# A change to a kernel

A Trainium2 kernel in raw Bass. Each change is traced through the code before it is run; then its result is given, and at the end why.

## The inputs

From the reference program:

~~~python
D_MODEL = 1024
BATCH = 1
SEQ = 256
DEPTH = 2
GRID_W = 64
CTX_LEN = 256
ROPE_THETA = 10000.0
NORM_EPS = 1e-6
NEG_INF = -1e30
BLOCK = 128
WINDOW = 128
A_HEADS = 8
A_KV_HEADS = 2
A_HEAD_DIM = 64
B_HEADS = 4
B_QK_DIM = 64
B_V_DIM = 2 * B_QK_DIM
A_Q_W = A_HEADS * A_HEAD_DIM
A_KV_W = A_KV_HEADS * A_HEAD_DIM
B_QK_W = B_HEADS * 2 * B_QK_DIM
B_V_W = B_HEADS * B_V_DIM
AB_Q_W = A_Q_W + B_QK_W
AB_IN_W = AB_Q_W + 2 * A_KV_W + B_QK_W + B_V_W
AB_OUT_W = A_Q_W + B_V_W
C_HEADS = 16
C_Q_LORA = 384
C_KV_LORA = 256
C_NOPE = 64
C_ROPE = 32
C_V = 64
C_IN_W = C_Q_LORA + C_KV_LORA + C_ROPE
C_OUT_W = C_HEADS * C_V
FFN_HIDDEN = ((8 * D_MODEL + 3 * 256 - 1) // (3 * 256)) * 256
N_EVEN = (DEPTH + 1) // 2
N_ODD = DEPTH // 2
F32 = jnp.float32
DEPTH_2 = 1
HGRN_HEADS = 4
HGRN_DK = 128
HGRN_DV = 128
HGRN_WIDTH = HGRN_HEADS * HGRN_DK
HGRN_CHUNK = 64
SGU_GROUPS = 4
SGU_CHUNK = 128
SGU_WIDTH = 512
SGU_GROUP_DIM = SGU_WIDTH // SGU_GROUPS
N_EXPERTS = 16
EXPERT_FF = 2048
def setup_inputs(seed=0):
    out = dict(first_inputs(seed))
    for name, value in second_inputs(seed + 1).items():
        if name != "x":
            out[name + "_2"] = value
    return out
def setup_inputs(seed=0):
    import zlib
    import numpy as np
    out = dict(_drawn_inputs(seed))
    spreads = {}
    factors = {'ab_sink': 8.0,
     'diff_lambda': 2.82,
     'diff_subln_g': 2.972,
     'mla_q_norm_g': 8.0,
     'mla_kv_norm_g': 3.647,
     'ctx_2': 6.524,
     'c_ctx_2': 8.0,
     'ada_b_2': 2.875,
     'norm_mix_w_2': 3.489,
     'norm_ffn_w_2': 3.742,
     'hgrn_lb_logits_2': 8.0,
     'hgrn_norm_w_2': 8.0,
     'sgu_norm_w_2': 6.056,
     'sgu_b_2': 6.521}
    for name, (base, spread) in spreads.items():
        noise = np.random.default_rng([zlib.crc32(name.encode()), seed]).standard_normal(out[name].shape)
        drawn = base * np.exp(spread * noise) if base else spread * noise
        out[name] = jnp.asarray(drawn.astype(out[name].dtype))
    for name, factor in factors.items():
        out[name] = (out[name] * factor).astype(out[name].dtype)
    return out
~~~

## The kernel

This version passes the check below. Parts that the changes do not touch are left out, as marked.

~~~python
import math
from contextlib import ExitStack
import concourse.bass as bass
import numpy as np
from concourse import mybir
ALU = mybir.AluOpType
ACT = mybir.ActivationFunctionType
F32 = mybir.dt.float32
U8 = mybir.dt.uint8
AX_X = mybir.AxisListType.X
P = 128
D = 1024
# ... lines 13 to 26 left out
LAM_INIT = 0.8 - 0.6 * math.exp(0.0)
# ... lines 28 to 30 left out
NE, EF, CAP = 16, 2048, 32
# ... lines 32 to 34 left out
BANKS = 8
TURN = 7
SMALL = 16 * 2
# ... lines 38 to 50 stand in the diff
               ("ada_b2", 48), ("norm_g", 64), ("norm_mix", 8), ("norm_ffn", 8),
               ("final", 8), ("subln", 1), ("q_norm", 3), ("kv_norm", 2), ("lb", 16), ("hgrn_norm", 4)):
    VT[_n] = _at
    _at += _w
VT_W = _at
def tables():
    f = np.zeros((P, TAB_W), np.float32)
    def put(name, a):
        o, w = FT[name]
        f[:a.shape[0], o:o + a.shape[1]] = a
    put("ident", np.eye(P, dtype=np.float32))
    put("ones", np.ones((P, P), np.float32))
# ... lines 63 to 77 left out
    put("cos_ab", np.concatenate([c, c]))
    put("sin_ab", np.concatenate([s, s]))
    put("perm_ab", np.kron(np.eye(2, dtype=np.float32), p))
    c, s, p = rope(ROPE)
    put("cos_c", np.concatenate([np.ones((NOPE, TX), np.float32), c]))
    put("sin_c", np.concatenate([np.zeros((NOPE, TX), np.float32), s]))
    pc = np.zeros((CQK, CQK), np.float32)
    pc[NOPE:, NOPE:] = p
    put("perm_c", pc)
# ... lines 87 to 89 left out
    put("window", np.concatenate([win[:P], win[P:]], 1))
    bef = (k < q).astype(np.float32)
    put("before", np.concatenate([bef[:P], bef[P:]], 1))
    put("slot", np.tile(np.arange(CAP, dtype=np.float32), (P, 1)))
    put("eps", np.full((P, 1), EPS, np.float32))
# ... lines 95 to 103 left out
MASK_W = (2 * len(LEVELS) + 1) * P
def vector_rows(a):
    flat = np.zeros((3 * P, P), np.float32)
    for name, v in (("ada_b0", a["ada_b"][0]), ("ada_b1", a["ada_b"][1]), ("c", a["c"]), ("c_ctx", a["c_ctx"]),
                    ("c_2", a["c_2"]), ("c_ctx_2", a["c_ctx_2"]), ("ada_b2", a["ada_b_2"]), ("norm_g", a["norm_g"]),
                    ("norm_mix", a["norm_mix_w_2"]), ("norm_ffn", a["norm_ffn_w_2"]), ("final", a["final_norm_w_2"]),
                    ("subln", a["diff_subln_g"]), ("q_norm", a["mla_q_norm_g"]), ("kv_norm", a["mla_kv_norm_g"]),
# ... lines 111 to 116 left out
        self.sem, self.planned = sem, 0
# ... lines 118 to 121 left out
def build(nc, A, tab_f, tab_m, vrows, out, last=99):
    es = ExitStack()
    with es:
        def sb(name, shape, dt=F32):
            return es.enter_context(nc.sbuf_tensor(name, shape, dt))
        def sem(name):
            return es.enter_context(nc.semaphore(name))
# ... lines 129 to 132 left out
        FTAB = sb("FTAB", [P, FT_W])
        MASK = sb("MASK", [P, MASK_W], U8)
        VEC = sb("VEC", [P, 3 * P])
        MOD = sb("MOD", [P, 3, 48, 2])
        AMP = sb("AMP", [P, 3, 2, KD, 2])
        GATE = sb("GATE", [P, 2, 2, KD, 2])
        RS = sb("RS", [P, T2])
        SC = sb("SC", [P, KD, 2, 32])
        ST = sb("ST", [P, 2, 8])
        SINK = sb("SINK", [P, AH])
        LAM = sb("LAM", [P, 8])
        LB = sb("LB", [P, 6, 8])
        SGS = sb("SGS", [P, 16])
        RTR = sb("RTR", [P, 72])
        ps = es.enter_context(nc.psum_tensor("ps", [P, BANKS, 512], F32))
        def ft(name, n=None, p=P):
            o, w = FT[name]
            return FTAB[0:p, o:o + (n or w)]
        def vec(name, i=0, n=1):
            return VEC[:, VT[name] + i:VT[name] + i + n]
        ident, ones = ft("ident"), ft("ones")
# ... lines 154 to 160 left out
        small_loaded = sem("small_loaded")
# ... lines 162 to 167 left out
        cond_ready = sem("cond_ready")
# ... lines 169 to 182 left out
        ctx_loaded = sem("ctx_loaded")
# ... lines 184 to 187 left out
        x_loaded = sem("x_loaded")
# ... lines 189 to 208 left out
            job_at[label] = len(jobs)
            jobs.append(dmas)
        def rows(w, r0, r1, c0, c1):
# ... lines 212 to 220 stand in the diff
            w13, w2 = A["ffn_w13"][l], A["ffn_w2"][l]
            for i in range(KF // 2):
                def dst(half):
                    return lambda s: ring[:, s, :].rearrange("p (k g n) -> p k g n", k=KD, g=2)[:, :, half, :]
                job(("w13", l, i), *((dst(h), w13[:, h * FFN + i * 256:h * FFN + (i + 1) * 256]
                                      .rearrange("(k p) n -> p k n", p=P)) for h in range(2)))
# ... lines 227 to 235 stand in the diff
            job(("ab_out", i), rows(A["ab_w_out"][0], 0, D, i * 512, (i + 1) * 512))
        ffn_jobs(0)
        mw = A["mla_w_in"][0]
        job("mla_q", rows(mw, 0, D, 0, QL))
        job("mla_kv", rows(mw, 0, D, QL, QL + KVL + ROPE))
        for i in range(2):
            job(("wq_b", i), rows(A["mla_wq_b"][0], 0, QL, i * 768, (i + 1) * 768))
        job("wkv_b", rows(A["mla_wkv_b"][0], 0, KVL, 0, 2048))
        for i in range(2):
            job(("mla_out", i), rows(A["mla_w_out"][0], 0, D, i * 512, (i + 1) * 512))
        ffn_jobs(1)
        for i in range(11):
            c = [512, 1024, 1536, 0, 2048, 2560, 3072, 3584, 4096, 4608, 5120][i]
            job(("in2", i), rows(A["w_in_2"][0], 0, D, c, c + 512))
        job("branch_a", rows(A["w_branch_a_2"][0], 0, 512, 0, D))
        job("branch_b", rows(A["w_branch_b_2"][0], 0, 512, 0, D))
        for i in range(2):
            job(("out2", i), rows(A["w_out_2"][0], 0, D, i * 512, (i + 1) * 512))
# ... lines 254 to 256 left out
        for j, dmas in enumerate(jobs):
# ... lines 258 to 261 left out
        def take(pe, key, fixed=False):
            b = BANKS - 1 if fixed else sum(n for n in takes[:TURN]) % TURN
            use = takes[b]
            takes[b] += 1
            place[key] = (b, use + 1)
            if use:
                pe.wait_ge(bank_free[b], use)
            return b
# ... lines 270 to 291 left out
        def pe_dense(pe, key, w, col, H_, T, K=KD, M=P, pre=None):
            b = take(pe, key)
# ... lines 294 to 298 left out
        class Chain:
            def __init__(self, eng, own):
                self.eng, self.own, self.n = eng, own, 0
            def step(self, ins):
                self.n += 1
                ins.then_inc(self.own, 1)
                self.eng.wait_ge(self.own, self.n)
            def mark(self, ins, sig, value):
                s = sig.sem if isinstance(sig, Signal) else sig
                ins.then_inc(s, 1)
                self.eng.wait_ge(s, value)
            def free(self, ins, key):
                b, use = place[key]
                ins.then_inc(bank_free[b], 1)
                self.eng.wait_ge(bank_free[b], use)
# ... lines 314 to 319 stand in the diff
                b = take(pe, ("vec", i))
                nc.tensor.transpose(ps[:, b, 0:P], VROW[:, i, :], ident).then_inc(bank_full[b], 1)
        def dve_vectors(c):
            c.step(V.memset(SC[:], 0.0))
# ... lines 324 to 329 stand in the diff
                c.step(V.reduce_sum(LAM[:, i:i + 1], LV[:, 2 * i, :], axis=AX_X))
            l0 = vec("lb", 0, 16).rearrange("p (d t h) -> p d t h", d=2, t=2)
# ... lines 332 to 351 stand in the diff
            c.step(V.tensor_scalar(LB[:, 5, :], LB[:, 0, :], -1.0, 1.0, ALU.mult, ALU.add))
        ADA = ar(9728, 3, 512)
# ... lines 354 to 360 stand in the diff
                k = 2 * i + kk
                for j in range(4):
                    mm(ps[32 * j:32 * j + 32, b, :], SC[:, k, l // 2, :], w[:, kk, j * 512:(j + 1) * 512],
                       k == 0, k == 7, b if k == 7 and j == 3 else None)
            used()
        def pe_ada_turn(pe, l, g):
            b = take(pe, ("adaT", l, g))
            freed(pe, ("ada", l, g))
            for i in range(4):
                m = nc.tensor.transpose(ps[:, b, i * P:(i + 1) * P], ADA[:, g, i * P:(i + 1) * P], ident)
            m.then_inc(bank_full[b], 1)
        def dve_ada_rows(c, l, g):
            b = full_of(c.eng, ("ada", l, g))
            c.free(V.tensor_copy(ADA[:, g, :], ps[:, b, :]), ("ada", l, g))
        def dve_ada_turned(c, l, g):
            b = full_of(c.eng, ("adaT", l, g))
# ... lines 377 to 405 stand in the diff
                pe_ada_turn(pe, 1 + G // 3, G % 3)
            if i % 2 and n < 24:
                pe_ada_job(pe, 1 + n // 12, n % 12)
        def dve_ada_beside(c, i):
            G = (i - 8) // 8
            if i % 8 == 0 and 0 <= G < 6:
                dve_ada_rows(c, 1 + G // 3, G % 3)
            G = (i - 10) // 8
# ... lines 414 to 423 stand in the diff
            for k in range(KD):
                b = full_of(c.eng, (name, k))
                c.free(V.tensor_copy(X[:, k, t0:t0 + T], ps[:, b, 0:T]), (name, k))
        def act_squares(c, base, chunks, src, sq, wait):
            for k in range(chunks):
                wait(c.eng, k)
                c.mark(S.activation(sq(k), src(k), ACT.Square), squares_ready, base + k + 1)
        def pe_sums(pe, key, chunks, sq, T, wait):
            b = take(pe, key)
            for k in range(chunks):
                wait(pe, k)
                mm(ps[:, b, 0:T], ones, sq(k), k == 0, k == chunks - 1, b if k == chunks - 1 else None)
        def act_rstd(c, key, base, width, T, dst):
            b = full_of(c.eng, key)
            c.free(S.activation(dst, ps[:, b, 0:T], ACT.Ln, scale=1.0 / width, bias=ft("eps")), key)
            c.mark(S.activation(dst, dst, ACT.Exp, scale=-0.5), rstd_ready, base + 1)
        class Pre:
# ... lines 441 to 448 left out
            def act(self, c, wait):
                act_squares(c, self.sq, KD, lambda k: X[:, k, 0:self.T], self.squares, wait)
                act_rstd(c, ("sum", self.name), self.rs, D, self.T, RS[:, 0:self.T])
                for k in range(KD):
                    for h in range(self.halves):
# ... lines 454 to 456 left out
                        c.mark(S.activation(H[:, k, t], H[:, k, t], ACT.Identity,
                                              bias=MOD[:, self.l, 24 * self.w + k, h:h + 1]), h_ready, self.h + n + 1)
            def pe(self, pe):
                pe_sums(pe, ("sum", self.name), KD, self.squares, self.T,
                        lambda e, k: e.wait_ge(squares_ready.sem, self.sq + k + 1))
            def ready(self, pe):
                pe.wait_ge(h_ready.sem, self.h + KD * self.halves)
            def dve(self, c):
                c.eng.wait_ge(rstd_ready.sem, self.rs + 1)
                for k in range(KD):
                    for h in range(self.halves):
                        t = slice(h * TX, (h + 1) * TX)
                        c.mark(V.scalar_tensor_tensor(out=H[:, k, t], in0=X[:, k, t],
                                                        scalar=AMP[:, self.l, self.w, k, h:h + 1], in1=RS[:, t],
                                                        op0=ALU.mult, op1=ALU.mult),
                                 scaled_ready, self.sc + k * self.halves + h + 1)
        class Post:
# ... lines 474 to 483 left out
            def pe(self, pe):
                pe_sums(pe, ("sum", self.name), KD, self.SQ, self.T, lambda e, k: freed(e, (self.name, k)))
            def dve(self, c):
                c.eng.wait_ge(rstd_ready.sem, self.rs + 1)
                for k in range(KD):
# ... lines 489 to 493 left out
                    c.mark(V.tensor_tensor(X[:, k, 0:self.T], X[:, k, 0:self.T], self.Y(k), ALU.add),
                             x_ready, self.x + k + 1)
        PR = ar(12288, 2, 2, 512)
# ... lines 497 to 501 left out
        class Attention:
# ... lines 503 to 506 left out
            def pe_scores(self, pe, i):
                u = self.units[i]
                for m, (q, k) in enumerate(u.maps):
                    b = take(pe, ("s", u.key, m))
                    mm(ps[:, b, 0:u.nk], q, k, True, True, b)
            def pe(self, pe):
                n = len(self.units)
                for i in range(min(3, n)):
                    self.pe_scores(pe, i)
                for i, u in enumerate(self.units):
                    kc = u.nk // P
                    b = take(pe, ("t", u.key))
                    pe.wait_ge(probs_ready.sem, self.prob + i + 1)
                    for j in range(kc):
                        m = nc.tensor.transpose(ps[:, b, j * P:(j + 1) * P], PR[:, i % 2, 0, j * P:(j + 1) * P], ident)
                    m.then_inc(bank_full[b], 1)
                    if i + 3 < n:
                        self.pe_scores(pe, i + 3)
                    b = take(pe, ("o", u.key))
                    freed(pe, ("t", u.key))
                    o = u.out[0]
                    for j in range(kc):
                        mm(ps[o:o + u.dv, b, 0:P], u.vals[j], PT[:, i % 2, j, :], j == 0, j == kc - 1,
                           b if j == kc - 1 else None)
                    if self.pe_beside:
                        self.pe_beside(pe, i)
            def dve_stats(self, c, i):
                u = self.units[i]
                st = ST[:, i % 2, :]
                for m in range(len(u.maps)):
                    b = full_of(c.eng, ("s", u.key, m))
                    if u.mask is not None:
                        c.step(V.tensor_tensor(ps[:, b, 0:TX], ps[:, b, 0:TX], u.mask, ALU.add))
                    c.step(V.reduce_max(st[:, m:m + 1], ps[:, b, 0:u.nk], axis=AX_X))
                n = len(u.maps)
                if u.sink is not None:
                    c.step(V.tensor_scalar(st[:, 0:1], st[:, 0:1], u.scale, u.sink, ALU.mult, ALU.max))
                    ins = V.tensor_scalar(st[:, 2:3], st[:, 0:1], -1.0, None, ALU.mult)
                else:
                    ins = V.tensor_scalar(st[:, 2:2 + n], st[:, 0:n], -u.scale, None, ALU.mult)
                c.mark(ins, stat_ready, self.stat + i + 1)
            def act_exp(self, c, i):
# ... lines 549 to 553 left out
                if u.sink is not None:
                    c.step(S.activation(st[:, 5:6], u.sink, ACT.Exp, bias=st[:, 2:3]))
                for m in range(len(u.maps)):
                    b = place[("s", u.key, m)][0]
                    c.free(S.activation(PR[:, i % 2, m, 0:u.nk], ps[:, b, 0:u.nk], ACT.Exp, bias=st[:, 2 + m:3 + m],
                                        scale=u.scale, accum_out=st[:, 6 + m:7 + m]), ("s", u.key, m))
            def act(self, c):
# ... lines 561 to 563 left out
                for i, u in enumerate(self.units):
# ... lines 565 to 571 left out
            def dve_probs(self, c, i):
# ... lines 573 to 577 left out
                if u.sink is not None:
                    c.step(V.tensor_tensor(st[:, 6:7], st[:, 6:7], st[:, 5:6], ALU.add))
                c.step(V.reciprocal(st[:, 3:3 + n], st[:, 6:6 + n]))
                p0 = PR[:, i % 2, 0, 0:u.nk]
                ins = V.tensor_scalar(p0, p0, st[:, 3:4], None, ALU.mult)
                if n == 2:
                    c.step(ins)
                    c.step(V.tensor_tensor(st[:, 4:5], st[:, 4:5], LAM[:, 6:7], ALU.mult))
                    ins = V.scalar_tensor_tensor(out=p0, in0=PR[:, i % 2, 1, 0:u.nk], scalar=st[:, 4:5], in1=p0,
                                                 op0=ALU.mult, op1=ALU.add)
                c.mark(ins, probs_ready, self.prob + i + 1)
# ... lines 589 to 621 left out
        def act_ffn(c, l, T):
            for j in range(KF):
# ... lines 624 to 626 left out
                c.free(S.activation(TG[:, j % 2, 0:T], ps[:, b, 0:T], ACT.Silu), ("g", l, j))
# ... lines 628 to 636 left out
        TMP = ar(15104, TX)
        AB_CHUNKS = ([(0, j, j) for j in range(4)] + [(1, j, 6 + j) for j in range(4)] + [(2, 0, 4)]
                     + [(3, j, 10 + j) for j in range(4)])
# ... lines 640 to 645 stand in the diff
                freed(pe, ("qk", cq))
                mm(ps[:, b, 0:TX], ft("perm_ab"), QK[:, cq, 0:TX], True, True, b)
            for jb in range(5):
                n = AB_COLS[jb][1] - AB_COLS[jb][0]
                w = weights(pe, ("ab_in", jb))[:, 0:KD * n].rearrange("p (k n) -> p k n", k=KD)
                for jj, col, cq in AB_CHUNKS:
                    if jj == jb:
# ... lines 653 to 659 left out
                if jb in (2, 4):
                    for t in range(4):
                        b = take(pe, ("v", jb, t))
                        width, c0 = (P, P) if jb == 2 else (512, 0)
                        for k in range(KD):
                            mm(ps[:, b, 0:width], H[:, k, t * P:(t + 1) * P], w[:, k, c0:c0 + width], k == 0,
                               k == KD - 1, b if k == KD - 1 else None)
                if jb in (2, 3):
# ... lines 668 to 673 stand in the diff
                    if jj == jb and cq != 4:
                        b = full_of(c.eng, ("qk", cq))
                        c.free(S.activation(QK[:, cq, :], ps[:, b, :], ACT.Copy), ("qk", cq))
                if jb in (2, 4):
                    for t in range(4):
                        b = full_of(c.eng, ("v", jb, t))
                        dst, width = (VA[:, t, :], P) if jb == 2 else (VB[:, t, :], 512)
                        c.free(S.activation(dst, ps[:, b, 0:width], ACT.Copy), ("v", jb, t))
        def dve_rope(c, i, dst, key, tmp, cos, sin, rows=P):
# ... lines 683 to 685 left out
            if len(dst.shape) == 3:
                rot = rot.rearrange("p (a b) -> p a b", a=dst.shape[1])
            c.free(V.tensor_tensor(tmp, rot, sin, ALU.mult), key)
# ... lines 689 to 694 stand in the diff
                    for g in range(2):
                        for h in range(2):
# ... lines 697 to 702 stand in the diff
                r = slice(64 * (h % 2), 64 * (h % 2) + 64)
                k0 = 0 if qc < 2 else TX
                q = QK[r, h // 2, qc * P:(qc + 1) * P]
# ... lines 706 to 708 left out
                mask = ft("window")[:, qc * TX:(qc + 1) * TX] if qc < 2 else None
# ... lines 710 to 729 left out
        def dve_subln(c):
            for h in range(BH):
                c.eng.wait_ge(rstd_ready.sem, sub_rs + h + 1)
                c.mark(V.scalar_tensor_tensor(out=H[:, 4 + h, :], in0=H[:, 4 + h, :], scalar=LAM[:, 4:5],
                                                in1=SUB_RS[:, h, :], op0=ALU.mult, op1=ALU.mult), o_ready, sub_o + h + 1)
        def pe_out(pe, name, label, Hf, T, wait):
            wait(pe)
            for i in range(2):
                w = weights(pe, (label, i)).rearrange("p (k n) -> p k n", k=KD)
                for j in range(4):
                    b = take(pe, (name, 4 * i + j))
# ... lines 741 to 755 left out
        def pe_mla_in(pe, pre):
# ... lines 757 to 767 left out
            b = take(pe, "rot_kr")
            freed(pe, "kr")
            mm(ps[0:CQK, b, 0:TX], ft("perm_c", CQK, CQK), KR[0:CQK, 0:TX], True, True, b)
# ... lines 771 to 773 left out
            def rotate(i):
                b = take(pe, ("rotm", i))
                freed(pe, ("qm", i))
                for a in range(2):
                    mm(ps[0:CQK, b, a * TX:(a + 1) * TX], ft("perm_c", CQK, CQK), QM[0:CQK, 2 * i + a, :], True, True,
                       b if a else None)
            for i in range(8):
                if i % 4 == 0:
                    w = weights(pe, ("wq_b", i // 4))[:, 0:3 * 768].rearrange("p (k n) -> p k n", k=3)
                b = take(pe, ("qm", i))
# ... lines 784 to 795 left out
            for h in range(CH):
                b = take(pe, ("km", h))
# ... lines 798 to 800 left out
            for t in range(4):
                for g in range(2):
                    b = take(pe, ("vm", t, g))
# ... lines 804 to 829 left out
        def dve_mla_in(c):
            c.eng.wait_ge(rstd_ready.sem, lat_rs + 1)
            for j in range(3):
                c.mark(V.scalar_tensor_tensor(out=lat(j), in0=lat(j), scalar=vec("q_norm", j), in1=RS[:, 0:TX],
                                                op0=ALU.mult, op1=ALU.mult), lat_ready, j + 1)
            dve_rope(c, krope, KR[0:CQK, 0:TX], "rot_kr", MT[0:CQK, 0, :], ft("cos_c", p=CQK), ft("sin_c", p=CQK), CQK)
            c.eng.wait_ge(rstd_ready.sem, lat_rs + 2)
            for j in range(2):
                c.mark(V.scalar_tensor_tensor(out=lat_kv(j), in0=lat_kv(j), scalar=vec("kv_norm", j),
                                                in1=RSK.rearrange("p (a b) -> p a b", a=2),
                                                op0=ALU.mult, op1=ALU.mult), lat_ready, 4 + j)
            c.step(V.tensor_copy(KM[64:96, :, :], KR[64:96, :].unsqueeze(1).broadcast_to([32, CH, T2])))
            for i in range(8):
                two = [CQK, 2, TX]
                dve_rope(c, qrope + i, QM[0:CQK, 2 * i:2 * i + 2, :], ("rotm", i), MT[0:CQK, :, :],
                         ft("cos_c", p=CQK).unsqueeze(1).broadcast_to(two),
                         ft("sin_c", p=CQK).unsqueeze(1).broadcast_to(two), CQK)
# ... lines 847 to 860 left out
        BC = [ar(7168, HH, T2), ar(9216, HH, T2)]
        E_, QE, KE = ar(11264, HH, TX), ar(12288, HH, TX), ar(13312, HH, TX)
# ... lines 863 to 884 left out
        def act_hgrn_in(c):
# ... lines 886 to 899 left out
            for d in range(2):
# ... lines 901 to 903 left out
                for h in range(HH):
                    end = BC[d][:, h, T2 - 1:T2] if d == 0 else BC[d][:, h, TX:TX + 1]
                    ins = S.activation(E_[:, h, :], BC[d][:, h, TX:T2], ACT.Exp, scale=-1.0, bias=end)
                    c.mark(ins, left_ready, 4 * d + h + 1)
        def dve_hgrn_in(c):
# ... lines 909 to 915 left out
            for d in range(2):
                for h in range(HH):
                    c.eng.wait_ge(logf_ready.sem, 4 * d + h + 1)
                    c.step(V.tensor_scalar(FG[d][:, h, :], FG[d][:, h, :], -1.0, 1.0, ALU.mult, ALU.add))
                    for half in range(2):
# ... lines 921 to 923 left out
                        ins = V.tensor_tensor_scan(v, one, v, 0.0, ALU.mult, ALU.add)
# ... lines 925 to 987 left out
        def act_hgrn_scores(c):
# ... lines 989 to 999 left out
            for d in range(2):
                c.eng.wait_ge(qk_ready, len(LEV) + 1 + d)
                ins = S.activation(E_[:], BC[d][:, :, 0:TX], ACT.Exp)
                c.mark(ins, decay_ready, len(LEV) + 1 + d)
        def dve_hgrn_scores(c):
# ... lines 1005 to 1038 left out
            for g in range(2):
                b = full_of(c.eng, ("o2", g))
                ins = V.tensor_copy(O2[:, 2 * g:2 * g + 2, :], ps[:, b, :].rearrange("p (a t) -> p a t", a=2))
# ... lines 1042 to 1096 left out
        def act_gates(c):
# ... lines 1098 to 1113 left out
            S.activation(SGS[:, 0:8], SGS[:, 0:8], ACT.Exp, scale=-0.5).then_inc(svr_ready, 1)
        def dve_gates(c):
# ... lines 1116 to 1124 left out
            for t in range(2):
# ... lines 1126 to 1129 left out
                ins = V.reduce_sum(SGS[:, 4 * t:4 * t + 4],
# ... lines 1131 to 1165 left out
        EQ = ar(13824, TX)
# ... lines 1167 to 1221 left out
        def dve_route(c):
# ... lines 1223 to 1230 left out
            c.mark(V.tensor_tensor(aff3, aff3, RST[:, 6:8].unsqueeze(2).broadcast_to([P, 2, NE]), ALU.mult),
# ... lines 1232 to 1234 left out
            for i in range(NE // 2):
                b = full_of(c.eng, ("abc", i))
                for a in range(2):
                    for t in range(2):
# ... lines 1239 to 1243 left out
                        ins = V.scalar_tensor_tensor(out=EQ, in0=others, scalar=mine, in1=EQ, op0=ALU.is_gt, op1=ALU.add,
                                                     accum_out=rank3[:, t, e:e + 1])
                        (c.free(ins, ("abc", i)) if a and t else c.step(ins))
            for t in range(2):
                p3 = PICK[:, t, :].rearrange("p (e s) -> p e s", e=NE)
                c.step(V.tensor_tensor(p3, ft("slot").unsqueeze(1).broadcast_to([P, NE, CAP]),
                                       rank3[:, t, :].unsqueeze(2).broadcast_to([P, NE, CAP]), ALU.is_equal))
            for t in range(2):
                p3 = PICK[:, t, :].rearrange("p (e s) -> p e s", e=NE)
                g3 = PICKG[:, t, :].rearrange("p (e s) -> p e s", e=NE)
                ins = V.tensor_tensor(g3, p3, aff3[:, t, :].unsqueeze(2).broadcast_to([P, NE, CAP]), ALU.mult)
                (c.mark(ins, pick_ready, 1) if t else c.step(ins))
        w_gate, w_up, w_down = A["expert_w_gate_2"][0], A["expert_w_up_2"][0], A["expert_w_down_2"][0]
        GB, UB, TB, DB = 0, 2, 4, 6
        def sp_experts(sp):
            with sp.Fori(0, NE) as e:
                for j in range(JPE):
# ... lines 1261 to 1268 left out
                    sp.wait_ge(weights_used, e * JPE + (NJ + j - SLOTS + 1))
                    sp.dma_start(dst, src).then_inc(expert_loaded[s], 16)
        def pe_experts(pe):
# ... lines 1272 to 1274 left out
            with pe.Fori(0, NE // 4) as g:
                for q in range(4):
# ... lines 1277 to 1291 left out
                    for i in range(4):
                        m = nc.tensor.transpose(ps[:, TB + par, i * P:(i + 1) * P], HS[:, i * P:(i + 1) * P], ident)
# ... lines 1294 to 1305 left out
        def act_experts(c):
            c.step(S.activation(SGS[:, 8:9], ft("eps"), ACT.Silu))
            with c.eng.Fori(0, NE // 4) as g:
                for q in range(4):
# ... lines 1310 to 1312 left out
                    S.activation(GT, ps[:, GB + par, :], ACT.Silu).then_inc(silu_done, 1)
                    c.eng.wait_ge(turned, g * 4 + (q + 1))
                    S.activation(HT.rearrange("p a b -> p (a b)"), ps[:, TB + par, :], ACT.Copy).then_inc(hidt_ready, 1)
        def dve_experts(c):
            for k in range(KD):
                freed(c.eng, ("xs", k))
            for q in range(2):
                c.mark(V.tensor_copy(XSE[:, q, :, :], XS[:, :, q * CAP:(q + 1) * CAP]), xse_ready, q + 1)
            V.memset(SGS[:, 9:10], 0.0).then_inc(hid_done, 1)
            with c.eng.Fori(0, NE // 4) as g:
                for q in range(4):
# ... lines 1324 to 1333 left out
                    for t in range(4):
                        dst = YE[32 * q:32 * q + 32, bass.ds(g, 1), t * TX:(t + 1) * TX].rearrange("p a n -> p (a n)")
                        ins = V.tensor_copy(dst, ps[32 * t:32 * t + 32, DB + par, 0:TX])
                    ins.then_inc(ye_ready, 1)
        OUT = ar(0, 2, D)
        def pe_combine(pe):
            pe.wait_ge(ye_ready, NE)
            for k in range(KD):
                b = take(pe, ("comb", k))
                for g in range(4):
                    mm(ps[:, b, 0:TX], YE[:, g, k * P:(k + 1) * P], SGT[:, g, :], g == 0, g == 3, b if g == 3 else None)
        def dve_combine(c):
            for k in range(KD):
                b = full_of(c.eng, ("comb", k))
                c.free(V.scalar_tensor_tensor(out=X[:, k, 0:TX], in0=ps[:, b, 0:TX], scalar=MOD[:, 2, 40 + k, 0:1],
                                              in1=X[:, k, 0:TX], op0=ALU.mult, op1=ALU.add), ("comb", k))
        def pe_final(pe):
            pe_sums(pe, "sum_final", KD, lambda k: H[:, k, 0:TX], TX,
                    lambda e, k: e.wait_ge(squares_ready.sem, fin_sq + k + 1))
            for g in range(2):
                for t in range(2):
                    b = take(pe, ("out", t, g))
                    pe.wait_ge(fin_ready, 4 * g + 4)
                    for k in range(4):
                        m = nc.tensor.transpose(ps[:, b, k * P:(k + 1) * P], X[:, 4 * g + k, t * P:(t + 1) * P], ident)
# ... lines 1359 to 1363 left out
        def dve_final(c):
            c.eng.wait_ge(rstd_ready.sem, fin_rs + 1)
            for k in range(KD):
                c.mark(V.scalar_tensor_tensor(out=X[:, k, 0:TX], in0=X[:, k, 0:TX], scalar=vec("final", k),
# ... lines 1368 to 1372 left out
        pre0a = Pre("pre0a", 0, 0, 2)
# ... lines 1374 to 1392 left out
        CTX2 = ar(8192, 2, D)
        XIN = ar(0, 4, D)
        VROW = ar(4096, 3, P)
        LV = ar(4480, 4, 64)
        MASKF = ar(4736, MASK_W)
        block = es.enter_context(nc.Block())
# ... lines 1399 to 1407 stand in the diff
                freed(pe, ("v", 4, t))
            attn0.pe(pe)
# ... lines 1410 to 1427 left out
                freed(pe, ("o", ("m", CH - 1, qc)))
            pe_out(pe, "y1", "mla_out", lambda k: KM[:, 2 * k, 0:TX], TX, lambda e: None)
            post1a.pe(pe)
# ... lines 1431 to 1437 stand in the diff
            pe_hgrn_scores(pe)
            pe_gates(pe)
            pre2f.pe(pe)
            pe_route(pe, pre2f)
            if last > 1:
                pe_experts(pe)
                pe_combine(pe)
# ... lines 1445 to 1451 stand in the diff
                    sp.wait_ge(weights_used, j - SLOTS + 1)
                for dst, src in dmas:
                    sp.dma_start(dst(s), src).then_inc(slot_loaded[s], 16)
            if last > 1:
                sp_experts(sp)
                for t in range(2):
                    for g in range(2):
                        freed(sp, ("out", t, g))
                sp.dma_start(out[0].rearrange("(t p) n -> p t n", p=P), OUT[:]).then_inc(out_written, 16)
                sp.wait_ge(out_written, 16)
        @block.gpsimd
        def _(pool):
            pool.dma_start(LV.rearrange("p a b -> p (a b)"), A["diff_lambda"].rearrange("l a b -> l (a b)")
# ... lines 1465 to 1473 stand in the diff
                freed(pool, ("o2", g))
            pool.dma_start(WS, A["sgu_w_2"][0].rearrange("g t s -> t g s")).then_inc(late_loaded, 16)
            pool.dma_start(SGN, A["sgu_norm_w_2"][0:1, :].broadcast_to([P, 512])).then_inc(late_loaded, 16)
            pool.dma_start(BEFORE, tab_f[:, FT_W:TAB_W].rearrange("p (t k) -> p t k", t=2)).then_inc(late_loaded, 16)
            pool.dma_start(RW, A["router_w_2"][0].rearrange("(k p) e -> p k e", p=P)).then_inc(late_loaded, 16)
            pool.dma_start(SGB[0:1, :], A["sgu_b_2"].rearrange("l g t -> l (g t)")).then_inc(late_loaded, 16)
        @block.scalar
# ... lines 1481 to 1490 stand in the diff
            post0a.act(c)
            pre0f.act(c, lambda e, k: e.wait_ge(x_ready.sem, post0a.x + k + 1))
# ... lines 1493 to 1501 left out
            pre2a.act(c, lambda e, k: freed(e, ("ctx2", k)))
# ... lines 1503 to 1511 left out
        def _(dve):
            c = Chain(dve, dve_step)
            dve.wait_ge(small_loaded, SMALL)
            dve_vectors(c)
            dve_load(c, "x0", 0, T2)
# ... lines 1517 to 1522 stand in the diff
                dve_ada_beside(c, i)
            for l in (1, 2):
                dve_mods(c, l)
# ... lines 1526 to 1537 left out
            dve_load(c, "ctx2", TX, TX)
# ... lines 1539 to 1548 left out
_INS = ['x', 'ctx', 'ada_w', 'ffn_w13', 'ffn_w2', 'ab_w_in', 'ab_w_out', 'ab_sink',
# ... lines 1550 to 1553 left out
def kernel(**inputs):
# ... lines 1555 to 1560 left out
    tab_f, tab_m = tables()
    extra = {"tab_f": tab_f, "tab_m": tab_m, "vrows": vector_rows(inputs)}
# ... lines 1563 to 1569 left out
    build(nc, args, args["tab_f"], args["tab_m"], args["vrows"], out)
    r = _run(nc, [arrays], core_ids=[0])
    return r.results[0]["out_0"]
~~~

## The check

Each version is built for the chip and then run in the instruction-level simulator with its race detector on. The run must end, and the outputs must be finite and agree with the reference within bounds. A version can fail by a data race, a semaphore race, a deadlock, NaN or inf, wrong values, a read of memory that it has not written, or a refusal by the build. The simulator fills memory that was never written with NaN and refuses most reads of bytes that still belong to an earlier tile.

## Change 1, to the kernel above

~~~diff
--- before.py
+++ after.py
@@ -38,13 +38,14 @@
 JPE = 12
 FT = {}
 _at = 0
-for _n, _w in (("ident", 128), ("ones", 128), ("perm_ab", 128), ("perm_c", 128), ("cos_ab", 256), ("sin_ab", 256),
-               ("cos_c", 256), ("sin_c", 256), ("window", 512), ("slot", 32), ("eps", 1),
+for _n, _w in (("ident", 128), ("ones", 128), ("eps", 1), ("perm_ab", 128), ("perm_c", 128), ("cos_ab", 256),
+               ("sin_ab", 256), ("cos_c", 256), ("sin_c", 256), ("window", 512), ("slot", 32),
                ("before", 512)):
     FT[_n] = (_at, _w)
     _at += _w
 TAB_W = _at
 FT_W = FT["before"][0]
+FT_FIRST = FT["perm_ab"][0]
 VT = {}
 _at = 0
 for _n, _w in (("ada_b0", 48), ("ada_b1", 48), ("c", 8), ("c_ctx", 8), ("c_2", 8), ("c_ctx_2", 8),
@@ -212,9 +213,9 @@
             k, n = (r1 - r0) // P, c1 - c0
             return (lambda s: ring[:, s, 0:k * n].rearrange("p (k n) -> p k n", k=k),
                     w[r0:r1, c0:c1].rearrange("(k p) n -> p k n", p=P))
-        def ada_jobs(l):
+        def ada_jobs(l, which=range(12)):
             w = A["ada_w_2"][0] if l == 2 else A["ada_w"][l]
-            for i in range(12):
+            for i in which:
                 g, k = i // 4, 2 * (i % 4)
                 job(("ada", l, i), rows(w, k * P, (k + 2) * P, g * 2048, (g + 1) * 2048))
         def ffn_jobs(l):
@@ -227,9 +228,11 @@
             for n in range(KD):
                 job(("w2", l, n), rows(w2, 0, FFN, n * P, (n + 1) * P))
         AB_COLS = [(0, 512), (512, 1024), (1024, 1280), (1280, 1792), (1792, 2304)]
-        ada_jobs(0)
+        ada_jobs(0, range(4))
         for i, (a, b) in enumerate(AB_COLS):
             job(("ab_in", i), rows(A["ab_w_in"][0], 0, D, a, b))
+            if i < 4:
+                ada_jobs(0, range(4 + 2 * i, 6 + 2 * i))
         ada_jobs(1)
         ada_jobs(2)
         for i in range(2):
@@ -314,6 +317,9 @@
         V = nc.vector
         S = nc.scalar
         vec_ready = sem("vec_ready")
+        lam_ready = sem("lam_ready")
+        lam_exp = sem("lam_exp")
+        tables_loaded = sem("tables_loaded")
         def pe_vectors(pe):
             pe.wait_ge(small_loaded, SMALL)
             for i in range(3):
@@ -324,6 +330,15 @@
             for i in range(3):
                 b = full_of(c.eng, ("vec", i))
                 c.free(V.tensor_copy(VEC[:, i * P:(i + 1) * P], ps[:, b, 0:P]), ("vec", i))
+            V.tensor_scalar(LAM[:, 4:5], vec("subln"), 1.0 - LAM_INIT, None, ALU.mult).then_inc(vec_ready, 1)
+        def act_cond(c):
+            c.eng.wait_ge(vec_ready, 1)
+            for i, n in enumerate(("c", "c_ctx", "c_2", "c_ctx_2")):
+                ins = S.activation(SC[:, :, i // 2, i % 2], vec(n, 0, 8), ACT.Silu)
+                if i < 3:
+                    c.step(ins)
+            ins.then_inc(cond_ready, 1)
+        def dve_small(c):
             c.eng.wait_ge(side_loaded, 48)
             for i in range(2):
                 c.step(V.tensor_tensor(LV[:, 2 * i, :], LV[:, 2 * i, :], LV[:, 2 * i + 1, :], ALU.mult))
@@ -332,20 +347,16 @@
             lo = [LB[:, i, :].rearrange("p (d h) -> p d h", d=2) for i in range(6)]
             c.step(V.tensor_tensor(lo[0], l0[:, :, 0, :], l0[:, :, 1, :], ALU.max))
             c.step(V.tensor_tensor(lo[1], l0[:, :, 0, :], lo[0], ALU.subtract))
-            c.step(V.tensor_tensor(lo[2], l0[:, :, 1, :], lo[0], ALU.subtract))
-            ins = V.tensor_scalar(LAM[:, 4:5], vec("subln"), 1.0 - LAM_INIT, None, ALU.mult)
-            ins.then_inc(vec_ready, 1)
-        def act_cond(c):
-            c.eng.wait_ge(vec_ready, 1)
-            for i, n in enumerate(("c", "c_ctx", "c_2", "c_ctx_2")):
-                c.step(S.activation(SC[:, :, i // 2, i % 2], vec(n, 0, 8), ACT.Silu))
+            c.mark(V.tensor_tensor(lo[2], l0[:, :, 1, :], lo[0], ALU.subtract), lam_ready, 1)
+            c.step(V.tensor_copy(MASK[:], MASKF))
+        def act_lam(c):
+            c.eng.wait_ge(lam_ready, 1)
             c.step(S.activation(LAM[:, 2:4], LAM[:, 0:2], ACT.Exp))
-            S.activation(LB[:, 1:3, :], LB[:, 1:3, :], ACT.Exp).then_inc(cond_ready, 1)
-        def dve_small(c):
-            c.eng.wait_ge(cond_ready, 1)
+            S.activation(LB[:, 1:3, :], LB[:, 1:3, :], ACT.Exp).then_inc(lam_exp, 1)
+        def dve_lam(c):
+            c.eng.wait_ge(lam_exp, 1)
             c.step(V.tensor_tensor(LAM[:, 5:6], LAM[:, 3:4], LAM[:, 2:3], ALU.subtract))
             c.step(V.tensor_scalar(LAM[:, 6:7], LAM[:, 5:6], LAM_INIT, None, ALU.subtract))
-            c.step(V.tensor_copy(MASK[:], MASKF))
             c.step(V.tensor_tensor(LB[:, 3, :], LB[:, 1, :], LB[:, 2, :], ALU.add))
             c.step(V.reciprocal(LB[:, 4, :], LB[:, 3, :]))
             c.step(V.tensor_tensor(LB[:, 0, :], LB[:, 1, :], LB[:, 4, :], ALU.mult))
@@ -354,7 +365,7 @@
         def pe_ada_job(pe, l, n):
             g, i = n // 4, n % 4
             if i == 0:
-                take(pe, ("ada", l, g), fixed=l > 0)
+                take(pe, ("ada", l, g), fixed=True)
             b = place[("ada", l, g)][0]
             w = weights(pe, ("ada", l, n)).rearrange("p (k n) -> p k n", k=2)
             for kk in range(2):
@@ -377,29 +388,28 @@
             src = ps[:, b, :].rearrange("p (i j s) -> p j i s", i=4, j=4)[:, :, :, 0:2]
             dst = MOD[:, l, 16 * g:16 * g + 16, :].rearrange("p (j i) s -> p j i s", j=4)
             c.free(V.tensor_copy(dst, src), ("adaT", l, g))
-        def dve_mods(c, l):
-            bias = vec(f"ada_b{l}", 0, 48).unsqueeze(2).broadcast_to([P, 48, 2])
-            c.step(V.tensor_tensor(MOD[:, l, :, :], MOD[:, l, :, :], bias, ALU.add))
+        def dve_mods(c, l, lo=0, hi=6):
+            n = 8 * (hi - lo)
+            bias = vec(f"ada_b{l}", 8 * lo, n).unsqueeze(2).broadcast_to([P, n, 2])
+            c.step(V.tensor_tensor(MOD[:, l, 8 * lo:8 * hi, :], MOD[:, l, 8 * lo:8 * hi, :], bias, ALU.add))
             for w in range(2):
-                g = vec("norm_g", (l * 4 + 2 * w) * 8, 8) if l < 2 else vec(("norm_mix", "norm_ffn")[w], 0, 8)
-                c.step(V.scalar_tensor_tensor(out=AMP[:, l, w, :, :], in0=MOD[:, l, 24 * w + 8:24 * w + 16, :],
-                                              scalar=1.0, in1=g.unsqueeze(2).broadcast_to([P, 8, 2]),
-                                              op0=ALU.add, op1=ALU.mult))
-                if l < 2:
+                if lo <= 3 * w + 1 < hi:
+                    g = vec("norm_g", (l * 4 + 2 * w) * 8, 8) if l < 2 else vec(("norm_mix", "norm_ffn")[w], 0, 8)
+                    c.step(V.scalar_tensor_tensor(out=AMP[:, l, w, :, :], in0=MOD[:, l, 24 * w + 8:24 * w + 16, :],
+                                                  scalar=1.0, in1=g.unsqueeze(2).broadcast_to([P, 8, 2]),
+                                                  op0=ALU.add, op1=ALU.mult))
+                if l < 2 and lo <= 3 * w + 2 < hi:
                     g = vec("norm_g", (l * 4 + 2 * w + 1) * 8, 8).unsqueeze(2).broadcast_to([P, 8, 2])
                     c.step(V.tensor_tensor(GATE[:, l, w, :, :], MOD[:, l, 24 * w + 16:24 * w + 24, :], g, ALU.mult))
         def pe_adaln0(pe):
             pe.wait_ge(cond_ready, 1)
-            for n in range(12):
+            for n in range(4):
                 pe_ada_job(pe, 0, n)
-            for g in range(3):
-                pe_ada_turn(pe, 0, g)
+            pe_ada_turn(pe, 0, 0)
         def dve_adaln0(c):
-            for g in range(3):
-                dve_ada_rows(c, 0, g)
-            for g in range(3):
-                dve_ada_turned(c, 0, g)
-            dve_mods(c, 0)
+            dve_ada_rows(c, 0, 0)
+            dve_ada_turned(c, 0, 0)
+            dve_mods(c, 0, 0, 2)
         def pe_ada_beside(pe, i):
             n, G = i // 2, (i - 9) // 8
             if i % 8 == 1 and 0 <= G < 6:
@@ -414,10 +424,11 @@
             if i % 8 == 2 and 0 <= G < 6:
                 dve_ada_turned(c, 1 + G // 3, G % 3)
         def pe_load(pe, name, stage, tcs, ready):
-            ready(pe)
             for k in range(KD):
                 b = take(pe, (name, k))
                 for t in range(tcs):
+                    if k == 0:
+                        ready(pe, t)
                     m = nc.tensor.transpose(ps[:, b, t * P:(t + 1) * P], stage[:, t, k * P:(k + 1) * P], ident)
                 m.then_inc(bank_full[b], 1)
         def dve_load(c, name, t0, T):
@@ -640,6 +651,7 @@
         ROPED = [c for _, _, c in AB_CHUNKS[:9]] + [5] + [c for _, _, c in AB_CHUNKS[9:]]
         rope_base = roped.plan(len(ROPED))
         def pe_ab_in(pe, pre):
+            pe.wait_ge(tables_loaded, 16)
             turn = []
             def rotate(cq):
                 b = take(pe, ("rot", cq))
@@ -668,6 +680,12 @@
                     while turn:
                         rotate(turn.pop(0))
                 used()
+                if jb == 2:
+                    pe_ada_turn(pe, 0, 1)
+                if jb < 4:
+                    for n in range(4 + 2 * jb, 6 + 2 * jb):
+                        pe_ada_job(pe, 0, n)
+            pe_ada_turn(pe, 0, 2)
         def act_ab_in(c):
             for jb in range(5):
                 for jj, col, cq in AB_CHUNKS:
@@ -689,6 +707,7 @@
             c.step(V.tensor_tensor(dst, dst, cos, ALU.mult))
             c.mark(V.tensor_tensor(dst, dst, tmp, ALU.add), roped, i + 1)
         def dve_ab_in(c):
+            c.eng.wait_ge(tables_loaded, 16)
             for i, cq in enumerate(ROPED):
                 if cq == 4:
                     b = full_of(c.eng, ("qk", 4))
@@ -697,6 +716,13 @@
                             ins = V.tensor_copy(QK[64 * h:64 * h + 64, 4 + g, :], ps[64 * g:64 * g + 64, b, :])
                             (c.free(ins, ("qk", 4)) if g + h == 2 else c.step(ins))
                 dve_rope(c, rope_base + i, QK[:, cq, 0:TX], ("rot", cq), TMP, ft("cos_ab"), ft("sin_ab"))
+                if i == 6:
+                    dve_ada_rows(c, 0, 1)
+                if i == 9:
+                    dve_ada_turned(c, 0, 1)
+            dve_ada_rows(c, 0, 2)
+            dve_ada_turned(c, 0, 2)
+            dve_mods(c, 0, 2, 6)
         ab_units = []
         for h in range(AH):
             for qc in range(4):
@@ -1399,9 +1425,9 @@
         @block.tensor
         def _(pe):
             pe_vectors(pe)
-            pe_load(pe, "x0", XIN, 4, lambda e: e.wait_ge(x_loaded, 32))
+            pe_load(pe, "x0", XIN, 4, lambda e, t: e.wait_ge(x_loaded, 16 * (t // 2 + 1)))
+            pre0a.pe(pe)
             pe_adaln0(pe)
-            pre0a.pe(pe)
             pe_ab_in(pe, pre0a)
             pe.wait_ge(roped.sem, rope_base + len(ROPED))
             for t in range(4):
@@ -1431,7 +1457,7 @@
             pre1f.pe(pe)
             pe_ffn(pe, 1, TX, pre1f)
             post1f.pe(pe)
-            pe_load(pe, "ctx2", CTX2, 2, lambda e: e.wait_ge(ctx_loaded, 16))
+            pe_load(pe, "ctx2", CTX2, 2, lambda e, t: e.wait_ge(ctx_loaded, 16))
             pre2a.pe(pe)
             pe_hgrn_in(pe, pre2a)
             pe_hgrn_state(pe)
@@ -1445,7 +1471,6 @@
                 pe_final(pe)
         @block.sync
         def _(sp):
-            sp.wait_ge(small_loaded, SMALL)
             for j, dmas in enumerate(jobs):
                 s = j % SLOTS
                 if j >= SLOTS:
@@ -1465,9 +1490,6 @@
                            .broadcast_to([P, 256])).then_inc(side_loaded, 16)
             pool.dma_start(SINK[:], A["ab_sink"][0:1, :].broadcast_to([P, AH])).then_inc(side_loaded, 16)
             pool.dma_start(MASKF, tab_m).then_inc(side_loaded, 16)
-            for i, w in enumerate(("x", "ctx")):
-                pool.dma_start(XIN[:, 2 * i:2 * i + 2, :], A[w][0].rearrange("(t p) n -> p t n", p=P)
-                               ).then_inc(x_loaded, 16)
             pool.wait_ge(x_ready.sem, post1a.x + KD)
             pool.dma_start(CTX2, A["ctx_2"][0].rearrange("(t p) n -> p t n", p=P)).then_inc(ctx_loaded, 16)
             for g in range(2):
@@ -1481,10 +1503,15 @@
         def _(act):
             c = Chain(act, act_step)
             act.dma_start(VROW, vrows).then_inc(small_loaded, 16)
-            act.dma_start(FTAB[:], tab_f[:, 0:FT_W]).then_inc(small_loaded, 16)
+            act.dma_start(FTAB[:, 0:FT_FIRST], tab_f[:, 0:FT_FIRST]).then_inc(small_loaded, 16)
+            for i, w in enumerate(("x", "ctx")):
+                act.dma_start(XIN[:, 2 * i:2 * i + 2, :], A[w][0].rearrange("(t p) n -> p t n", p=P)
+                              ).then_inc(x_loaded, 16)
+            act.dma_start(FTAB[:, FT_FIRST:FT_W], tab_f[:, FT_FIRST:FT_W]).then_inc(tables_loaded, 16)
             act.wait_ge(small_loaded, SMALL)
             act_cond(c)
             pre0a.act(c, lambda e, k: freed(e, ("x0", k)))
+            act_lam(c)
             act_ab_in(c)
             attn0.act(c)
             act_subln(c)
@@ -1517,6 +1544,7 @@
             dve_small(c)
             dve_adaln0(c)
             pre0a.dve(c)
+            dve_lam(c)
             dve_ab_in(c)
             attn0.dve(c)
             for i in range(len(ab_units), len(ab_units) + 3):
~~~

### Trace

1. The hunks, in diff order.
- FT order: `eps` moves to column 256; new `FT_FIRST`.
- `ada_jobs(l, which)`: the weight jobs of layer 0 are interleaved with `ab_in`.
- New semaphores `lam_ready`, `lam_exp`, `tables_loaded`.
- `dve_vectors`, `act_cond`, `dve_small`, `act_lam`, `dve_lam`: the LAM, LB, MASK work is split and moved.
- `pe_ada_job`: `fixed=True`, so layer 0 uses bank 7.
- `dve_mods(lo, hi)`: MOD, AMP and GATE in parts; `pe_adaln0` and `dve_adaln0` keep only g=0.
- `pe_load`: `ready(pe, t)` moves inside the loop, for k=0 only.
- `pe_ab_in` and `dve_ab_in`: `tables_loaded` waits, plus ada g=1 and g=2.
- Tensor block: x0 waits become `16 * (t // 2 + 1)`, and `pre0a.pe` goes before `pe_adaln0`.
- Sync block drops its `small_loaded` wait. The pool's x and ctx loads go to the Activation queue, and FTAB is loaded in two parts.
- ACT gains `act_lam`; DVE gains `dve_lam`.

2. Table columns. ident is 0..127, ones 128..255, eps 256, so `FT_FIRST` = 257. The first part holds exactly those three. The later names add up to the same total, and `before` stays last, so `FT_W` is unchanged. `put` and `ft` both look the offset up by name. The two DMAs write disjoint columns. Does anything read columns from 257 on too early? `pe_ab_in` and `dve_ab_in` each start with a wait for `tables_loaded` >= 16, which is the full count of a single DMA. Printed uses of perm, cos, window and slot come after those on PE and DVE. The early ACT use is `ft("eps")`, covered by `small_loaded` 32.

3. Weight order. Jobs run ada 0-3, ab 0, ada 4,5, ab 1, ada 6,7, ab 2, ada 8,9, ab 3, ada 10,11, ab 4. PE runs n=0..3, then jb=0 followed by `range(4, 6)`, jb=1 with 6,7, jb=2 with 8,9, jb=3 with 10,11, then jb=4. The two sequences match. Dropping the sync wait only starts the ring loads earlier; the ring's placement is in left-out lines, but no printed initial load targets it.

4. Bank 7. Could the fixed bank deadlock? g=0 is use 1. n=4 takes use 2 and waits for `bank_free[7]` >= 1, which comes from `dve_ada_rows(c, 0, 0)` in `dve_adaln0`, before `dve_ab_in`. g=1 fills through n=7 at the end of jb=1. DVE copies it after i=6, the rope of cq=8. Its rotation is issued no later than the flush `while turn` at jb=2, which precedes `pe_ada_turn(pe, 0, 1)`. That turn waits for the rows copy, so it resolves. `dve_ada_turned(c, 0, 1)` follows i=9 (cq=5), also flushed in jb=2. g=2 takes use 3 at n=8, after PE has already passed `freed` of g=1. It is copied after i=13; its rotations are flushed in jb=3, and n=11 is issued at the end of jb=3. `pe_ada_turn(pe, 0, 2)` after jb=4 is then served. The other banks rotate over seven, and no printed take issued before the PE work that ends one of these stalls needs a bank whose DVE release lies behind that stall.

5. Modulation. `dve_mods(c, 0, 0, 2)` adds bias to 0..15 and computes AMP w=0, since 0<=1<2; GATE w=0 fails 2<2. Group 0 supplies exactly MOD 0..15. The call with 2, 6 covers 16..47: GATE w=0 (2), AMP w=1 (4), GATE w=1 (5). Nothing is added twice. `pre0a` reads only shift 0..7 and AMP w=0, so that closes too.

6. LAM and LB order. `vec_ready` now fires right after the VEC copies, each of which was waited on through `c.free`. ACT writes SC and signals `cond_ready`. `lam_ready` is marked after the waited steps writing LAM 0:2 and LB 0..2. ACT reaches `act_lam` after `pre0a.act`, which needs DVE's `pre0a.dve`; DVE waits for `lam_exp` only after that. There is no cycle. The unwaited write of `LAM[:, 4:5]` reaches later DVE reads through ACT's `vec_ready` wait and then `lam_exp`. LV is now read while ACT may write squares; the placement of `pre0a.squares` is left out, so this rests open, with no claim.

7. PE order. `pre0a.pe` before `pe_adaln0`: the sums need squares, which ACT produces after `act_cond` and the x0 frees. Those need only `dve_load`. ACT then waits for scaled data while PE goes on to adaln. `cond_ready` is given before any square. No cycle here.

8. The x0 load. ACT issues two DMAs back to back, x into `XIN[:, 0:2, :]` and ctx into `XIN[:, 2:4, :]`, both incrementing `x_loaded` by 16, with no wait between them. PE at k=0, t=0 waits for `16 * (0 // 2 + 1)` = 16, again at t=1, and for 32 at t=2,3. Before, the only wait was 32. Does 16 mean that the x load has landed? Per the Trainium skill's "DMA: Bandwidth & Descriptors", each DMA contributes up to sixteen independent +1 writes, and two in flight on one semaphore can fill a count of 16 between them while the first is incomplete. That page also says completion is not FIFO per issuing engine.

9. Concretely, 128 partitions give k=16. If fifteen engines finish x and one of them also finishes its ctx share, the value is 16 while one engine's eight partitions of x are still missing. The transpose `stage[:, t, k * P:(k + 1) * P]` at t=0 reads all 128 partitions. What else could order it? The only earlier PE wait on loads is `small_loaded` 32, which concerns VROW and the first part of FTAB. Nothing closes the question: the wait for 16 can be met by different increments.

10. Other shared semaphores. `small_loaded` is waited at 32 of 32, `side_loaded` at 48 of 48, `tables_loaded` at 16 of 16. The partial wait on `x_loaded` stands alone among the printed initial loads.

11. Weighing. Bank order, weight order, table columns and modulation hold. The one fault is the threshold 16 on a semaphore shared by two unordered DMAs, met at the start of PE's x0 load. It shows as an ambiguous semaphore wait first, with the data race on XIN as its consequence. The residual doubt is whether the detector treats two DMAs of one queue as ordered. The forecast is a semaphore race.

Verdict before the run: it fails with a semaphore race (chance of passing: 22 in 100).

### Result

The version failed with a semaphore race.

~~~text
SemaphoreRace: PE (I-57) waits for semaphore $147 x_loaded >= 16, which can be met by Activation (I-5625) (incremented it to 16) and also by Activation (I-5626) (incremented it to 32): on hardware the wait may pass after either.
~~~

## Trying a fix

Steps 8 and 9 found this fault: PE (I-57) waits for $147 x_loaded >= 16, while Activation (I-5625) and (I-5626), the x and ctx loads, both raise it. The early start needs one semaphore per load, each awaited at its full 16.

~~~diff
--- before.py
+++ after.py
@@ -188,4 +188,5 @@
         gates_ready = sem("gates_ready")
         x_loaded = sem("x_loaded")
+        xctx_loaded = sem("xctx_loaded")
         silu_done = sem("silu_done")
         hid_done = sem("hid_done")
@@ -1426,5 +1427,5 @@
         def _(pe):
             pe_vectors(pe)
-            pe_load(pe, "x0", XIN, 4, lambda e, t: e.wait_ge(x_loaded, 16 * (t // 2 + 1)))
+            pe_load(pe, "x0", XIN, 4, lambda e, t: e.wait_ge((x_loaded, xctx_loaded)[t // 2], 16))
             pre0a.pe(pe)
             pe_adaln0(pe)
@@ -1507,5 +1508,5 @@
             for i, w in enumerate(("x", "ctx")):
                 act.dma_start(XIN[:, 2 * i:2 * i + 2, :], A[w][0].rearrange("(t p) n -> p t n", p=P)
-                              ).then_inc(x_loaded, 16)
+                              ).then_inc((x_loaded, xctx_loaded)[i], 16)
             act.dma_start(FTAB[:, FT_FIRST:FT_W], tab_f[:, FT_FIRST:FT_W]).then_inc(tables_loaded, 16)
             act.wait_ge(small_loaded, SMALL)
~~~

At k=0, t=0 and 1 wait only for the x load, and t=2 and 3 only for the ctx load, each at its complete count, so no other increment can meet a wait. PE passes both before any later chunk. One more semaphore is used. A left-out wait for x_loaded >= 32 would now deadlock, though none is likely. The larger risk is a hidden race on LV or the ring, whose neighbours' placement is left out; the printed order makes it unlikely. Chance of passing: 85 in 100.

The patched version passed the check.

The run confirms that the patch cures the fault; the patched version was not run on a chip. It adds no order between the two loads and gives up no part of the change: the first two transposes may still start before ctx has landed, at the price of one more semaphore. The forecast guessed that no left-out line waits for `x_loaded` at 32; the run, which ended, agrees.

## Why change 1 failed

The deciding rule is in the Trainium skill's "DMA: Bandwidth & Descriptors": a DMA's 16 is made of increments from engines that finish independently, so two DMAs in flight on one semaphore can fill a partial count together. Before the change a single wait for 32, the full count of both loads, protected the transposes. A chip could be harmed: the page reports stale partitions from this pattern on trn2. Stale x in this kernel was not run.

The trace in hindsight. Steps 8 and 9 decided it, and they hold. The result settles the doubt in step 11: issue on one queue does not make the checker take the ctx load's increments as ordered after those of the x load, and nothing orders them after the wait for 16 either. Step 3 rested on left-out lines for the ring's placement, and step 6 left open where `pre0a.squares` lies against LV. The patched version keeps both arrangements and passed, so the check found no fault there; that settles nothing about a chip. Step 4's flushes rest partly on left-out lines, with the same support. No second fault was named beyond the XIN race that follows from the same wait.

To carry over. When one wait for the full count is split into waits for partial counts, check whether several DMAs that can be in flight together increment that semaphore; issue on one queue does not make 16 mean that the first has landed.
